# A change to a kernel

A Trainium2 kernel in raw Bass. Each change is traced through the code before it is run; then its result is given, and at the end why.

## The inputs

From the reference program:

~~~python
D_MODEL = 2048
BATCH = 1
SEQ = 256
DEPTH = 1
DEC_BATCH = 8
DEC_SEQ = 4
PAST_LEN = 2048
PAGE_SIZE = 128
SSM_EXPAND = 2
D_INNER = SSM_EXPAND * D_MODEL
HEAD_DIM = 64
SSM_HEADS = D_INNER // HEAD_DIM
N_GROUPS = 8
HEADS_PER_GROUP = SSM_HEADS // N_GROUPS
D_STATE = 128
CONV_WIDTH = 4
CONV_DIM = D_INNER + 2 * N_GROUPS * D_STATE
CHUNK = 128
S5_WIDTH = D_MODEL
S5_GROUP = 16
S5_GROUPS = S5_WIDTH // S5_GROUP
S5_STATE = 64
D_FF = ((8 * D_MODEL // 3 + 255) // 256) * 256
EPS = 1e-6
OFF_XBC = D_INNER
OFF_DT = OFF_XBC + CONV_DIM
OFF_U = OFF_DT + SSM_HEADS
OFF_GA = OFF_U + S5_WIDTH
OFF_GB = OFF_GA + D_MODEL
IN_DIM = OFF_GB + D_MODEL
kernel_name = 'hybrid_ssd_s5_gated_decoder_step'
~~~

The reference program's inputs, by name, type and shape:

~~~text
x_prompt: float32 [1, 256, 2048]
x_sample: float32 [8, 4, 2048]
state_ssm: float32 [1, 8, 64, 64, 128]
state_conv: float32 [1, 8, 3, 6144]
state_s5_re: float32 [1, 8, 128, 64]
state_s5_im: float32 [1, 8, 128, 64]
norm_mix_pre: float32 [1, 2048]
norm_mix_post: float32 [1, 2048]
norm_ffn_pre: float32 [1, 2048]
norm_ffn_post: float32 [1, 2048]
w_in: float32 [1, 2048, 16448]
conv_w: float32 [1, 4, 6144]
conv_b: float32 [1, 6144]
dt_bias: float32 [1, 64]
a_log: float32 [1, 64]
d_ssm: float32 [1, 64]
norm_ssm: float32 [1, 4096]
w_ssm_out: float32 [1, 4096, 2048]
s5_lambda_re: float32 [1, 128, 64]
s5_lambda_im: float32 [1, 128, 64]
s5_log_dt: float32 [1, 128]
s5_b_re: float32 [1, 128, 64, 16]
s5_b_im: float32 [1, 128, 64, 16]
s5_c_re: float32 [1, 128, 16, 64]
s5_c_im: float32 [1, 128, 16, 64]
s5_d: float32 [1, 2048]
w_glu: float32 [1, 2048, 4096]
w_out: float32 [1, 2048, 2048]
w_ffn_up: float32 [1, 2048, 11264]
w_ffn_down: float32 [1, 5632, 2048]
~~~

## The kernel

This version passes the check below. Parts that the changes do not touch are left out, as marked.

~~~python
from contextlib import ExitStack
import numpy as np
import concourse.bass as bass
from concourse import mybir
F32 = mybir.dt.float32
F32R = mybir.dt.float32r
ALU = mybir.AluOpType
ACT = mybir.ActivationFunctionType
ds = bass.ds
P = 128
D_MODEL = 2048
SEQ = 256
# ... lines 13 to 82 left out
SHARED = {
# ... lines 84 to 100 left out
    'ya_stored': ('prompt_state_stored', 128), 'gate_stored': ('conv_stored', 768), 'mix_normed': ('off1_scaled', 8),
# ... lines 102 to 108 left out
    'rstd2_spread': ('heads_ready', 8 + 16), 'rstd2_ready': ('xdt_ready', 24), 'f_scaled': ('conv_rows_ready', 8),
    'fw_ready': ('y_rounded', 32), 'f_turned': ('cb_masked', 8), 'fT_copied': ('btok_ready', 8),
    'r_product': ('conv_tapped', 144), 'r_copied': ('conv_in_ready', 48), 't_product': ('conv_rows', 48),
# ... lines 112 to 136 left out
def build(nc, a, o):
# ... lines 138 to 196 left out
    cnew, at = sb("cnew", [P, 6, 27], F32, at)
# ... lines 198 to 215 left out
    cout, at = sb("cout", [27, 768], F32, at)
# ... lines 217 to 258 left out
    assert used["ln5"][0] >= used["cacc"][0] and at <= used["cnew"][0]
# ... lines 260 to 300 left out
    with ExitStack() as ctx:
        acc = [ctx.enter_context(nc.psum_tensor(f"acc{i}", [P, 512], F32)) for i in range(4)]
        side = [ctx.enter_context(nc.psum_tensor(f"side{i}", [P, 512], F32)) for i in range(4)]
        s0, s1, s2, s3 = side
# ... lines 305 to 307 left out
        def sem(name):
            name, _ = SHARED.get(name, (name, 0))
            if name not in sems:
                sems[name] = ctx.enter_context(nc.semaphore(name))
            return sems[name]
# ... lines 313 to 321 left out
        def wait(eng, name, v):
            if not isinstance(v, int) or v > 0:
                eng.wait_ge(*reach(name, v))
# ... lines 325 to 329 left out
        def front(i):
            return (s2, s3) if i % 2 == 0 else (s0, s1)
# ... lines 332 to 336 left out
        def groups_stored(eng):
            eng.wait_ge(sem("conv_stored"), 96 * NG)
# ... lines 339 to 343 left out
        def _(sp):
# ... lines 345 to 360 left out
                return w[kc * 512:(kc + 1) * 512, :].rearrange("(t p) n -> p t n", p=P)
            def rows2(w, kc):
                return w[kc * 512:(kc + 1) * 512, :].rearrange("(t p) (s n) -> p t s n", p=P, s=2)
            st = a['state_ssm'][0].rearrange("b (g h) p n -> g b (h p) n", g=NG)
            so = o['ssm_sample'][0].rearrange("b (g h) p n -> g b (h p) n", g=NG)
            def unit(v, g, u):
                i, h = u // 2, u % 2
                return v[g, 4 * h:4 * h + 4, i * P:(i + 1) * P, :].rearrange("b q n -> q b n")
            po = o['ssm_prompt'][0, 0].rearrange("(g h) p n -> g (h p) n", g=NG)
            cs_in = a['state_conv'][0].rearrange("b k c -> (b k) c")
            cs_out = o['conv_sample'][0].rearrange("b k c -> (b k) c")
            cp_out = o['conv_prompt'][0, 0]
            def conv_history(n):
                wait(sp, "history_turned", n)
                wait(sp, "h0_read", n * 8 - 8)
                sp.dma_start(cst[:, 0:P], cs_in[:, ds(n * P + D_INNER, P)]).then_inc(sem("history_landed"), 16)
                sp.dma_start(cst[:, P:2 * P], cs_in[:, ds(n * P + (D_INNER + NG * NS), P)]).then_inc(sem("history_landed"), 16)
                sp.dma_start(cst[:, 2 * P:], cs_in[:, ds(n * 512, 512)]).then_inc(sem("history_landed"), 16)
            def conv_store(n):
                sp.wait_ge(sem("conv_rows_ready"), n + 1)
                for dst, r0, r1 in ((cp_out, 0, 3), (cs_out, 3, 27)):
                    sp.dma_start(dst[:, ds(n * P + D_INNER, P)], cout[r0:r1, 0:P]).then_inc(sem("conv_stored"), 16)
                    sp.dma_start(dst[:, ds(n * P + (D_INNER + NG * NS), P)], cout[r0:r1, P:2 * P]).then_inc(sem("conv_stored"), 16)
                    sp.dma_start(dst[:, ds(n * 512, 512)], cout[r0:r1, 2 * P:]).then_inc(sem("conv_stored"), 16)
            def acs_load(n, k):
                v = abc[:, 2 * k:2 * k + 2, :].rearrange("p h t -> p (h t)")
                src = acs_dram.rearrange("(g h) t -> g (h t)", g=NG)[ds(n, 1), 2 * k * T:(2 * k + 2) * T]
                sp.dma_start(v, src.to_broadcast([P, 2 * T])).then_inc(sem("acs_landed"), 16)
            def decay_load(n):
                src = eac_dram.rearrange("(g i h) t -> h g i t", g=NG, h=2)
                for h in range(2):
# ... lines 392 to 398 stand in the diff
                        wait(sp, "h0_updated", g * 8)
                        wait(sp, "off2_added", g)
                        decay_load(g)
                if ssd and conv and t in (18, 19, 20, 21):
                    if t == 18:
                        sp.wait_ge(sem("y2_ready"), g + 1)
                    acs_load(g + 1, t - 18)
                if conv and t == 2:
                    conv_history(g + 1)
                if not ssd:
                    return
                if 6 <= t < 10:
                    u = t - 6
                    if not isinstance(g, int) or g > 0:
                        sp.wait_ge(h0_stored[u], g * 32)
                    sp.dma_start(h0[:, u], unit(st, g, u)).then_inc(h0_landed[u], 16)
                if t == 15:
                    sp.wait_ge(sem("prompt_state_ready"), g + 1)
                    sp.dma_start(po[g].rearrange("(i q) n -> q i n", q=P), pout[:, :].rearrange("q (i n) -> q i n", i=4)).then_inc(sem("prompt_state_stored"), 16)
                if 18 <= t < 22 or 23 <= t < 27:
                    u = t - 18 - t // 23
                    sp.wait_ge(sem("h0_updated"), g * 8 + (u + 1))
                    sp.dma_start(unit(so, g, u), h0[:, u % 4]).then_inc(h0_stored[u % 4], 16)
                if 19 <= t < 23:
                    u = t - 15
                    sp.wait_ge(h0_stored[u % 4], g * 32 + 16)
                    sp.dma_start(h0[:, u % 4], unit(st, g, u)).then_inc(h0_landed[u % 4], 16)
            def group_chunk(t, g):
                j, kc, n = (t - 8) // 4, (t - 8) % 4, g + 1
                c, q = chunk_at(g, t), quarter(g, t)
                if j == 0:
# ... lines 430 to 477 left out
            def lambda_load():
                sp.wait_ge(sem("conv_out"), 6 * NG)
                sp.wait_ge(sem("conv_rows_turned"), NG)
# ... lines 481 to 485 left out
            def s5_states_load(k):
                sp.wait_ge(sem("h0_read"), 8 * NG)
                sp.wait_ge(sem("prompt_state_stored"), 16 * NG)
                sp.wait_ge(sem("conv_stored"), 96 * NG)
                v = a[('state_s5_re', 'state_s5_im')[k]][0].rearrange("b (g p) n -> g p b n", g=2)
                for g2 in range(2):
                    sp.dma_start(sn5[:, k, :, g2 * S5N:(g2 + 1) * S5N], v[g2]).then_inc(sem("s5_states_landed"), 16)
            def c_load(k, g2):
                sp.wait_ge(sem("y2_ready"), NG)
                wait(sp, "c_landed", 32 * k)
                v = a[('s5_c_re', 's5_c_im')[k]][0].rearrange("(g b p) c n -> g (p c) b n", g=2, p=8)[g2]
                sp.dma_start(cn5[:, k, :, g2 * S5N:(g2 + 1) * S5N], v).then_inc(sem("c_landed"), 16)
            def u_chunk(c, k, kc):
                col = OFF_U + U_ORDER[k] * 256
                load(c, c // 4, c % 4, rows(w_in, kc)[:, :, col:col + 256])
            def u2_load(q, e):
                if q == 0:
                    sp.wait_ge(*reach("bbar_ready", 1))
                sp.wait_ge(sem("u_stored"), 16 * (2 * q + 2))
                wait(sp, "u2_landed", 256 * q)
                for j in range(4):
                    src = u_dram.rearrange("(g p e c) (j k) -> e j g c p k", g=2, e=2, c=S5C, j=4)[e, j][:, :, q * 8:(q + 1) * 8]
                    r = e * 64 + j * 16
                    dst = u2[r:r + 16, q * 16:(q + 1) * 16, :].rearrange("c (p g) k -> c g p k", g=2)
                    for g2 in range(2):
                        sp.dma_start(dst[:, g2], src[g2]).then_inc(sem("u2_landed"), 16)
            def y_load(q):
                sp.wait_ge(sem("y5_stored"), 16 * 16 * (q + 1))
                wait(sp, "yt_landed", 32 * q)
                for h in range(2):
                    src = y5_dram.rearrange("(h i p) t -> h p i t", h=2, p=P)[h, :, 2 * q:2 * q + 2, :]
                    sp.dma_start(yt5[:, 4 * q + 2 * h:4 * q + 2 * h + 2, :], src).then_inc(sem("yt_landed"), 16)
            for t in range(28):
                c = chunk_at(7, t)
                if t < 8:
                    g2_chunk(t, c, c // 4, 6)
# ... lines 522 to 528 stand in the diff
            for z in range(SLOTS):
                c = C_TAIL + z
                if z < 8:
                    g2_chunk(z, c, c // 4, 7)
                elif z < GATE0:
                    u_chunk(c, 5 + (z - U_LATE) // 4, z % 4)
                else:
                    k, kc = (z - GATE0) // 4, z % 4
                    load(c, c // 4, kc, rows(w_in, kc)[:, :, OFF_GA + k * 256:OFF_GA + (k + 1) * 256])
                if z in (1, 3):
                    c_load(1, z // 2)
                if z in (4, 5):
                    s5_states_load(z - 4)
                for q, first in enumerate((12, 14, 20, 28)):
                    if z in (first, first + 1):
                        u2_load(q, z - first)
                if z == SCAN0 + 3:
                    sp.wait_ge(sem("q_matrices"), 16)
                    v = a['s5_d'].rearrange("o (g p e c) -> o e g p c", g=2, e=2, c=S5C)
                    for e in range(2):
                        dst = dd5[64 * e:64 * e + 64, :, :].rearrange("x (p g) c -> x g p c", g=2)
                        for g2 in range(2):
                            sp.dma_start(dst[:, g2], v[:, e, g2].to_broadcast([64, PAIRS // 2, S5C])).then_inc(sem("skip_landed"), 16)
                for q in range(4):
                    if z == out_slot(2 * q + 1) + 9:
                        y_load(q)
            def mix_load(k, b):
                for w in range(3):
                    sp.dma_start(mixb[:, b, w, :], mix_dram[:, w, ds(k, 1), :].rearrange("p o t -> p (o t)")).then_inc(sem(f"mix_landed{b}"), 16)
            def glu_chunks(k):
# ... lines 559 to 679 left out
        def _(act):
            copy = lambda out, in_, **k: nc.scalar.activation(out, in_, ACT.Copy, **k)
            act.dma_start(vraw[0:16, 2, :], a['norm_mix_pre'][0].rearrange("(i p) -> i p", p=P)).then_inc(sem("pre_landed"), 16)
            def split(c, q, slot, n=1024):
# ... lines 684 to 686 left out
                copy(w_hi[:, slot, 0:n], raw[:, slot, 0:n]).then_inc(hi_ready, 1)
# ... lines 688 to 698 left out
            for i in range(KT):
                act.wait_ge(sem("x_turned"), i + 1)
                copy(h_hi[:, i, :], x_bank[i % 6][:, 0:T], scale=vec[:, N_PRE + i:N_PRE + i + 1]).then_inc(sem("h_rounded"), 1)
# ... lines 702 to 705 left out
            def conv_in(k, n, c_last, par):
# ... lines 707 to 713 left out
                copy(craw[:, b, 3:3 + SEQ], src[:, 0:SEQ])
                row = craw[:, b, SEQ + 3:XR].rearrange("p (b t) -> p b t", t=7)
                copy(row[:, :, 3:7], src[:, SEQ:T].rearrange("p (b t) -> p b t", t=DL))
                copy(row[:, :, 0:3], hist[:, k, :].rearrange("p (b t) -> p b t", t=3)).then_inc(sem("conv_in_ready"), 1)
                act.wait_ge(sem("conv_in_ready"), n * 6 + (k + 1))
                act.wait_ge(sem("conv_vectors"), n + 1)
                nc.scalar.activation(cacc[:, b, :], craw[:, b, 0:XO], ACT.Identity, bias=gcv[:, 0, k:k + 1],
                                     scale=gcv[:, 1, k:k + 1]).then_inc(sem("conv_tap0"), 1)
            def conv_tanh(k, n):
                act.wait_ge(sem("conv_tapped"), n * 18 + 3 * (k + 1))
                nc.scalar.activation(cth[:, k % 2, :], cacc[:, k % 2, :], ACT.Tanh).then_inc(sem("conv_tanh"), 1)
            def z_tanh(k, n, c_last, par):
                act.wait_ge(multiplied, c_last + 1)
                wait(act, "z_done", n * 4 + (k - 1))
                if k < 2:
                    act.wait_ge(sem("conv_out"), n * 6 + 6)
                nc.scalar.activation(th[:, k % 2, :], acc_of(par, 11 + k // 2)[k % 2][:, 0:T], ACT.Tanh, scale=0.5).then_inc(sem("z_tanh"), 1)
            def seg_exp(c, g):
                act.wait_ge(sem("seg_clamped"), g * 3 + (c + 1))
                t0, n = TOK[c]
                v = abc[0:n, :, t0:t0 + n]
                nc.scalar.activation(v, v, ACT.Exp).then_inc(sem("seg_exp"), 1)
            def side_work(t, g, par, ssd, conv, part="both"):
                n = g + 1
                c0 = chunk_at(g, 0)
                if ssd and part != "conv":
                    for k in (2, 3) if t == 0 else ():
                        z_tanh(k, g, c0 - 1 if not (isinstance(g, int) and g == 0) else C_IT0 - 1, 1 - par)
                    if t == 1:
                        act.wait_ge(sem("b_turned"), g + 1)
                        copy(btok[:, 0:2, :], s0[:, 0:256].rearrange("p (c n) -> p c n", c=2))
# ... lines 745 to 750 stand in the diff
                        copy(xws[64:96, :], offe[0:32, :]).then_inc(sem("xws_rounded"), 1)
                    if t == 7:
                        act.wait_ge(sem("ht_ready"), g + 1)
                        copy(ht[:, :], s1[:, :]).then_inc(sem("ht_copied"), 1)
                    if t == 9:
                        act.wait_ge(sem("prompt_state"), g + 1)
                        wait(act, "prompt_state_stored", g * 16)
                        copy(pout[:, :], s3[:, :]).then_inc(sem("prompt_state_ready"), 1)
                    for u in (H0_TURNS[t - 1], H0_TURNS[t - 1] + 1) if t - 1 in H0_TURNS else ():
                        act.wait_ge(sem("h0_turned"), g * 8 + (u + 1))
                        if u >= 2:
                            act.wait_ge(sem("h0_read"), g * 8 + (u - 1))
                        copy(h0t[:, u % 2, :], (s3 if u % 2 == 0 else s1)[:, :]).then_inc(sem("h0t_copied"), 1)
                    if t == 22:
                        act.wait_ge(sem("h0_read"), g * 8 + 8)
                        copy(ht[:, :], s0[:, :]).then_inc(sem("read_copied"), 1)
                    if t == 24:
                        act.wait_ge(sem("y_gated"), g + 1)
                        if not (isinstance(g, int) and g == 0):
                            act.wait_ge(multiplied, chunk_at(g, 8))
                        for i in range(4):
                            copy(y_hi[:, i, :], yb[:, i, :], scale=gnv[:, 0, i:i + 1]).then_inc(sem("y_rounded"), 1)
                    if t == 27:
                        act.wait_ge(sem("y_split"), g * 4 + 4)
                        nc.scalar.activation(yb[:, :, :], yb[:, :, :], ACT.Square).then_inc(sem("y_squared"), 1)
                if conv and part != "ssd":
                    if t == 5:
                        act.wait_ge(sem("history_turned"), n + 1)
                        wait(act, "conv_in_ready", n * 6)
                        copy(hist[:, :, :], s0[:, 0:144].rearrange("p (k b) -> p k b", k=6)).then_inc(sem("history_ready"), 1)
                        act.wait_ge(sem("history_ready"), n + 1)
                    for j in range(3):
                        if t in (12 + 4 * j, 13 + 4 * j):
                            conv_in(2 * j + t % 4, n, chunk_at(g, 11 + 4 * j), par)
                        if t in (14 + 4 * j, 15 + 4 * j):
                            conv_tanh(2 * j + t % 4 - 2, n)
                    if t in (24, 25, 27):
# ... lines 788 to 798 stand in the diff
            copy(dtT[:, :], acc[0][0:HEADS, 0:T]).then_inc(sem("dt_copied"), 1)
            for t in range(8, 28):
                split_at(-1, t)
                if t == 9:
                    side_work(5, -1, 1, False, True)
                    act.wait_ge(sem("dt_biased"), 1)
                    nc.scalar.activation(dw[:, 1, :], dw[:, 0, :], ACT.Abs).then_inc(sem("dt_act"), 1)
                    act.wait_ge(sem("dt_act"), 1)
                    nc.scalar.activation(dw[:, 2, :], dw[:, 1, :], ACT.Exp, scale=-1.0).then_inc(sem("dt_act"), 1)
                    nc.scalar.activation(rowv[:, 1, :], rowv[:, 1, :], ACT.Exp).then_inc(sem("a_exp"), 1)
                    act.wait_ge(sem("dt_u"), 1)
                    nc.scalar.activation(dw[:, 4, :], dw[:, 3, :], ACT.Ln).then_inc(sem("dt_act"), 1)
                if t == 12:
                    act.wait_ge(sem("acs_turned"), 1)
                    copy(acsT[:, :], s1[0:HEADS, 0:T]).then_inc(sem("acs_copied"), 1)
                    nc.scalar.activation(eacT[:, :], s1[0:HEADS, P:T], ACT.Exp).then_inc(sem("acs_copied"), 1)
                    act.wait_ge(sem("acs_copied"), 2)
                    act.dma_start(acs_dram, acsT[:, :]).then_inc(sem("acs_stored"), 16)
                    act.dma_start(eac_dram, eacT[:, :]).then_inc(sem("acs_stored"), 16)
                if t == 14:
                    act.wait_ge(sem("dec_raw"), 1)
                    nc.scalar.activation(tokv[:, DEC:CDEC + 1, :], tokv[:, DEC:CDEC + 1, :], ACT.Exp).then_inc(sem("dec_ready"), 1)
                side_work(t, -1, 1, False, True)
            for x in (0, 1):
                side_work(x, 0, 0, True, True)
            for t in range(8, 28):
                split_at(0, t)
                for x in STEPS0[t]:
                    side_work(x, 0, 0, True, True, "both" if x < 8 else "ssd")
                side_work(t, 0, 0, True, True, "conv")
# ... lines 829 to 834 left out
            def u_copy(k, m):
# ... lines 836 to 838 left out
                copy(uo[:, m, :].rearrange("p (j k) -> p j k", j=DL),
# ... lines 840 to 847 left out
            def norm(k, scale, eps, summed=None):
                act.wait_ge(*reach(*(summed or ("squares_summed", min(k, 3)))))
                act.activation(rstd[:, :], s0[:, 0:T], ACT.Sqrt, scale=scale, bias=eps1[:, eps:eps + 1]).then_inc(sem("rms_ready"), 1)
# ... lines 851 to 853 left out
            def c_copies(k):
                for h in range(2):
                    act.wait_ge(sem("c_turned"), 2 * k + h + 1)
                    copy(ct5[:, k, 32 * h:32 * h + 32, :], (s2 if h == 0 else s3)[:, :].rearrange("p (g c) -> p g c", c=S5C), scale=(1.0, -1.0)[k]).then_inc(sem("c_ready"), 1)
            def s5_parameters(t):
                if t == 9:
# ... lines 860 to 862 left out
                    copy(lam[:, :, :], s0[:, 0:3 * PAIRS].rearrange("p (k g) -> p k g", k=3)).then_inc(sem("lam_ready"), 1)
# ... lines 864 to 874 left out
                if t == 33:
                    act.wait_ge(*reach("s5_states_turned", 2))
                    for k in range(2):
                        copy(st5[:, 64:72, k, :], (s1 if k == 0 else s0)[:, :].rearrange("p (b g) -> p b g", b=DB)).then_inc(sem("s5_states_ready"), 1)
# ... lines 879 to 897 left out
            def p_copy(i, k):
# ... lines 899 to 902 left out
                copy(pw5[:, k, :, :], front(i)[k][:, :].rearrange("p (r m) -> p r m", m=P)).then_inc(sem("p_ready"), 1)
            def inputs_copy(i, part):
# ... lines 905 to 912 left out
                for e in range(2):
                    src = (back(i)[e] if part == 0 else front(i)[1 - e])[:, 0:2 * n * NK].rearrange("p (r c k) -> p c r k", c=2, k=NK)
                    copy(states[:, e, :, r0:r0 + n, :], src[:, :, :, 0:63])
                    copy(ends[:, e, :, r0:r0 + n, :], src[:, :, :, 63:72]).then_inc(sem("p_copied"), 1)
            def t_block(i):
# ... lines 918 to 921 left out
                for j in range(DL):
                    src = gs5[:, i * PB:i * PB + PB, :] if j == 3 else                         (s2, s3)[i % 2][:, (2 - j) * P:(3 - j) * P].rearrange("p (g c) -> p g c", c=S5C)
                    last = copy(tbd[:, i % 2, :, 16 * j:16 * j + 16], src)
                last.then_inc(sem("tbd_ready"), 1)
            def t_copy(i, h):
                act.wait_ge(*reach("t_product", i * 2 + (h + 1)))
                p0 = i * PB + 4 * h
                copy(u2[:, p0:p0 + 4, :], (s0, s1)[h][:, 0:4 * NK].rearrange("p (g k) -> p g k", k=NK)).then_inc(sem("t_copied"), 1)
            def states_lay(i):
# ... lines 931 to 933 left out
                copy(so5[:, i % 2, :, :, :].rearrange("p c g k -> p c k g"), st5[:, :, :, i * PB:i * PB + PB].rearrange("p k c g -> p c k g")).then_inc(sem("states_laid"), 1)
# ... lines 935 to 954 left out
            def v_round(j):
                act.wait_ge(sem("y5_product"), 16)
                act.wait_ge(*reach("s5_scanned", 1))
                for i in (2 * j, 2 * j + 1):
                    act.wait_ge(*reach("gelu_out", i + 1))
                    copy(v_hi[:, feature_tile(i), :], yt5[:, i, :]).then_inc(sem("v_rounded"), 1)
            def finals_copy(n):
                act.wait_ge(*reach("s5_finals_turned", n + 1))
                m = 4 if n < 4 else 2
                copy(fo5[:, 4 * n:4 * n + m, :], side[n % 4][0:PAIRS, 0:m * P].rearrange("p (b n) -> p b n", n=P)).then_inc(sem("fo_copied"), 1)
# ... lines 965 to 1015 left out
            def glu(k, b):
# ... lines 1017 to 1022 left out
                copy(mg_hi[:, ds(k, 1), :].rearrange("p o t -> p (o t)"), gl[:, b, 1, :]).then_inc(sem("glu_rounded"), 1)
# ... lines 1024 to 1034 left out
            def rows_copy(k, b, s_turned, s_copied, dst, packed=False):
# ... lines 1036 to 1039 left out
                copy(dst[:, 0:2, cols], b0[:, :].rearrange("p (c n) -> p c n", c=2))
# ... lines 1041 to 1045 left out
                copy(samples, b1[0:32, 0:256]).then_inc(sem(s_copied), 1)
# ... lines 1047 to 1070 left out
            def h2_round(j):
                for i in range(4 * j, 4 * j + 4):
                    act.wait_ge(*reach("x1_turned", i + 1))
                    copy(h_hi[:, i, :], turn_bank[i % 6][:, 0:T], scale=vec[:, N_FPRE + i:N_FPRE + i + 1]).then_inc(sem("h2_rounded"), 1)
# ... lines 1075 to 1100 left out
            copy(rstd[:, :], s3[:, 0:T]).then_inc(sem("rstd2_ready"), 1)
            def up(k, b, ahead=0):
# ... lines 1103 to 1108 left out
                copy(f_hi[:, ds(k, 1), :].rearrange("p o t -> p (o t)"), fg[:, b, 2, :]).then_inc(sem("f_rounded"), 1)
# ... lines 1110 to 1131 left out
        def _(dve):
# ... lines 1133 to 1139 left out
            for k, c in enumerate((2, 0, 1)):
# ... lines 1141 to 1146 left out
                if k == 1:
                    dve.wait_ge(sem("vec_turned"), 1)
                    dve.tensor_copy(vec[:, 0:16], s0[:, 0:16]).then_inc(vs, 1)
# ... lines 1150 to 1164 left out
            def conv_taps(k, n):
                b = k % 2
                dve.wait_ge(sem("conv_in_ready"), n * 6 + (k + 1))
                wait(dve, "conv_rows_turned", n)
                dve.tensor_copy(cnew[:, k, 0:3], craw[:, b, SEQ:SEQ + 3])
                row = craw[:, b, SEQ + 3:XR].rearrange("p (b t) -> p b t", t=7)
                dve.tensor_copy(cnew[:, k, 3:27].rearrange("p (b t) -> p b t", t=3), row[:, :, 4:7]).then_inc(sem("conv_rows"), 1)
# ... lines 1172 to 1211 left out
            def skip(c, bank, g, par):
                t0, n = TOK[c]
                for i in range(4):
                    last = stt(yb[:, i, t0:t0 + n], xc[:, par, 2 + i, t0:t0 + n], gnv[:, 1, i:i + 1],
                               bank[:, i * n:(i + 1) * n], ALU.mult, ALU.add)
# ... lines 1217 to 1224 left out
            def side_work(t, g, par, ssd, conv, part="both"):
                n = g + 1
                if ssd and part != "conv":
# ... lines 1228 to 1236 left out
                    if t == 1:
                        dve.wait_ge(sem("cb_ready"), g + 1)
                        tt(cbm[:, 0:SEQ].rearrange("s (c q) -> s c q", c=2), s1[:, 0:SEQ].rearrange("s (c q) -> s c q", c=2),
                           bc(tri[:, :], 2, 1), ALU.mult)
                        tt(cbm[0:32, SEQ:T], s1[0:32, SEQ:T], btri[:, :], ALU.mult).then_inc(sem("cb_masked"), 1)
                        dve.wait_ge(sem("x01_turned"), g + 1)
                        for c in range(2):
                            tt(by_head(xdt[:, c, :]), by_head((s2, s3)[c][:, :]), bc(gtv[:, DT + c, :], HD, 2),
# ... lines 1245 to 1253 left out
                    if t == 4:
                        dve.wait_ge(sem("x2_turned"), g + 1)
                        tt(by_head(xdt[0:32, 2, :]), by_head(s3[0:32, :]), bc(gtv[0:32, DT + 2, :], HD, 2),
# ... lines 1257 to 1273 left out
                    if t == 9:
                        dve.wait_ge(sem("y0_ready"), g + 1)
                        wait(dve, "y_summed", g * 3)
                        skip(0, s2, g, par)
                    if t == 11:
# ... lines 1279 to 1281 left out
                        tt(offe[:, :].rearrange("p (i q) -> p i q", i=4), s1[:, :].rearrange("p (i q) -> p i q", i=4),
                           ee[:, :, 0:P], ALU.mult).then_inc(sem("off1_scaled"), 1)
                        dve.wait_ge(sem("y1_ready"), g + 1)
                        skip(1, s2, g, par)
# ... lines 1286 to 1291 left out
                    if t == 12:
                        dve.wait_ge(sem("y2_ready"), g + 1)
                        skip(2, s0, g, par)
# ... lines 1295 to 1297 left out
                    if t - 1 in H0_PRODUCT:
                        u = H0_PRODUCT[t - 1]
                        dve.wait_ge(sem("h0_product"), g * 8 + (u + 1))
                        for r in range(4):
                            q = P + DL * (4 * (u % 2) + r) + DL - 1
                            last = stt(h0[:, u % 4, r, :], h0[:, u % 4, r, :], ee[:, u // 2, q:q + 1],
                                       s2[:, r * P:(r + 1) * P], ALU.mult, ALU.add)
                        last.then_inc(sem("h0_updated"), 1)
                    if t == 23:
                        dve.wait_ge(sem("off2_ready"), g + 1)
                        tt(offe[:, 0:P].rearrange("p (i q) -> p i q", i=4), s0[:, 0:P].rearrange("p (i q) -> p i q", i=4),
# ... lines 1309 to 1321 left out
                if conv and part != "ssd":
# ... lines 1323 to 1345 left out
            dve.tensor_copy(vec[:, 16:64], s0[:, 16:64]).then_inc(vs, 1)
            ts(vec[:, 64:304], s0[:, 64:304], 0.5, None, ALU.mult).then_inc(vs, 1)
            dve.tensor_copy(vec[:, 304:352], s0[:, 304:352]).then_inc(vs, 1)
# ... lines 1349 to 1366 left out
            for t in range(8, 28):
                split_at(-1, t)
                if t == 8:
                    dve.wait_ge(sem("dt_turned"), 1)
                    tt(dw[:, 0, 0:128].rearrange("p (c h) -> p c h", c=2), s1[:, 0:128].rearrange("p (c h) -> p c h", c=2),
                       bc(rowv[:, 0, :], 2, 1), ALU.add)
                    tt(dw[0:32, 0, 128:192], s1[0:32, 128:192], rowv[0:32, 0, :], ALU.add).then_inc(sem("dt_biased"), 1)
# ... lines 1374 to 1389 left out
                if t == 12:
                    dve.wait_ge(sem("acs_ready"), 1)
                    dve.tensor_copy(tokv[:, ACS:ACS + 2, :], s2[:, 0:128].rearrange("p (c h) -> p c h", c=2))
                    link(dve.tensor_copy(tokv[0:32, ACS + 2, :], s2[0:32, 128:192]))
                    tt(tokv[:, DEC:DEC + 2, :], s3[:, 0:128].rearrange("p (c h) -> p c h", c=2), tokv[:, ACS:ACS + 2, :], ALU.subtract)
                    tt(tokv[0:32, DEC + 2, :], s3[0:32, 128:192], tokv[0:32, ACS + 2, :], ALU.subtract)
                    dve.tensor_copy(tokv[:, CDEC, :], s3[:, 64:128]).then_inc(sem("dec_raw"), 1)
# ... lines 1397 to 1400 left out
            for t in range(8, 28):
                split_at(0, t)
                for x in STEPS0[t]:
                    side_work(x, 0, 0, True, True, "both" if x < 8 else "ssd")
# ... lines 1405 to 1542 left out
            def y_add(i):
                dve.wait_ge(*reach("t_copied", i * 2 + 2))
                for g2 in range(2):
                    dve.wait_ge(sem("y5_product"), i * 2 + (g2 + 1))
                    bank = ((s0, s1), (s2, s3))[i % 2][g2]
                    v = u2[:, i * PB:i * PB + PB, :].rearrange("p (r g) k -> p g r k", g=2)[:, g2]
                    tt(v, v, bank[:, 0:4 * NK].rearrange("p (g k) -> p g k", k=NK), ALU.add).then_inc(sem("s5_y_copied"), 1)
# ... lines 1550 to 1788 left out
        def _(pe):
            mm = pe.matmul
            one = dict(start=True, stop=True)
            def turn(out, in_):
                k = in_.shape[0]
                return pe.transpose(out, in_, ident[0:k, 0:k])
# ... lines 1795 to 1811 left out
            for r in range(WARM):
                mm(s2[:, 0:P], ones[:, :], ident[:, :], **one)
                if r == WARM - 10:
                    pe.wait_ge(sem("pre_landed"), 16)
                    turn(s0[:, 0:16], vraw[0:16, 2, :]).then_inc(sem("vec_turned"), 1)
            def x_turns(j):
                pe.wait_ge(sem("x_scales"), 3 + j)
                tiles = range(4 * j, 4 * j + 4)
                for tile_set in [(i,) for i in tiles] if j == 0 else (tiles,):
                    for i in tile_set:
                        if i >= 6:
                            pe.wait_ge(sem("h_ready"), i - 5)
                        for c, (t0, n) in enumerate(TOK[:2]):
                            turn(x_bank[i % 6][:, t0:t0 + n], xnat[0:n, c, i * P:(i + 1) * P])
                    for i in tile_set:
                        turn(x_bank[i % 6][:, SEQ:T], xnat[0:T - SEQ, 2, i * P:(i + 1) * P]).then_inc(sem("x_turned"), 1)
            def history(n):
                pe.wait_ge(sem("history_landed"), n * 48 + 48)
                for k in range(6):
                    if k == 0:
                        mm(s0[:, 0:24], cst[:, 0:P], ident[0:24, 0:24], **one)
                    else:
                        last = turn(s0[:, k * 24:(k + 1) * 24], cst[:, k * P:(k + 1) * P])
                last.then_inc(sem("history_turned"), 1)
            x_turns(0)
            for c in range(4):
                if c < 3:
                    x_turns(c + 1)
                if c == 2:
                    pe.wait_ge(sem("params_landed"), 16 * 11)
                    for src, n, col in ((2, 112, 0), (0, 96, 112), (1, 96, 208), (3, 48, 304)):
                        last = turn(s0[:, col:col + n], vraw[0:n, src, :])
# ... lines 1844 to 1846 left out
            def dt_turns():
                pe.wait_ge(sem("dt_copied"), 1)
                for c, (t0, n) in enumerate(TOK):
                    last = turn(s1[0:n, c * HEADS:(c + 1) * HEADS], dtT[:, t0:t0 + n])
                last.then_inc(sem("dt_turned"), 1)
            def running_sums():
                pe.wait_ge(sem("dta_ready"), 1)
                for c, (t0, n) in enumerate(TOK):
                    dta = tokv[0:n, DTA + c, :]
                    mm(s2[0:n, c * HEADS:(c + 1) * HEADS], tri[:, :] if c < 2 else btri[:, :], dta, **one)
                    last = mm(s3[0:n, c * HEADS:(c + 1) * HEADS], ones[:, :] if c < 2 else bones[:, :], dta, **one)
                last.then_inc(sem("acs_ready"), 1)
                for c, (t0, n) in enumerate(TOK):
                    last = mm(s1[0:HEADS, t0:t0 + n], tokv[0:n, DTA + c, :], tri[:, :] if c < 2 else btri[:, :], **one)
                last.then_inc(sem("acs_turned"), 1)
            def freed_for(l, g):
                if isinstance(g, int) and g == -1:
                    if l == 9:
                        pe.wait_ge(sem("dt_copied"), 1)
                elif isinstance(g, int) and g == 0:
                    if l == 8:
                        pe.wait_ge(sem("z_done"), 2)
                    if l == 9:
                        pe.wait_ge(sem("z_done"), 4)
                else:
                    if l < 2:
                        pe.wait_ge(sem("z_done"), g * 4 + (2 + 2 * l))
                    elif l < 10:
                        pe.wait_ge(sem("ya_added"), g * 16 + (2 * (l - 1) - 16))
                if l >= 10:
                    if isinstance(g, int) and g == 7:
                        pe.wait_ge(sem("u_ready"), 2 * (l - 9))
                    else:
                        pe.wait_ge(sem("conv_in_ready"), g * 6 + (6 + 2 * (l - 9)))
            def within(bank, c, g):
                t0, n = TOK[c]
                pe.wait_ge(sem("m_ready"), g * 3 + (c + 1))
                for j in range(HG):
                    r = 64 * (j % 2)
                    last = mm(bank[r:r + 64, (j // 2) * n:(j // 2 + 1) * n], xdt[0:n, c, j * HD:(j + 1) * HD],
                              abc[0:n, j, t0:t0 + n], **one)
                return last
            def side_work(t, g, par, ssd, conv, part="both"):
                n = g + 1
                bT, cT = xc[:, par, 0, :], xc[:, par, 1, :]
# ... lines 1892 to 1898 stand in the diff
                        last.then_inc(sem("b_turned"), 1)
                        for c, (t0, m) in enumerate(TOK):
                            last = mm(s1[0:m, t0:t0 + m], bT[:, t0:t0 + m], cT[:, t0:t0 + m], **one)
                        last.then_inc(sem("cb_ready"), 1)
                        for c in range(2):
                            for i in range(4):
                                last = turn((s2, s3)[c][:, i * P:(i + 1) * P], xc[:, par, 2 + i, c * P:(c + 1) * P])
                        last.then_inc(sem("x01_turned"), 1)
                    if t == 3:
                        pe.wait_ge(sem("btok_ready"), g + 1)
                        pe.wait_ge(sem("xdt_ready"), g * 3 + 2)
# ... lines 1910 to 1917 stand in the diff
                        within(s2, 0, g).then_inc(sem("y0_ready"), 1)
                    if t == 8:
                        for i in range(4):
                            v = s3[:, i * P:(i + 1) * P]
                            mm(v, xw[:, 3, i * P:(i + 1) * P], btok[:, 0, :], start=True, stop=False)
                            last = mm(v, xw[:, 1, i * P:(i + 1) * P], btok[:, 1, :], start=False, stop=True)
                        last.then_inc(sem("prompt_state"), 1)
                        pe.wait_ge(sem("ht_copied"), g + 1)
                        for i in range(4):
                            last = mm(s1[:, i * P:(i + 1) * P], ht[:, i * P:(i + 1) * P], cT[:, P:SEQ], **one)
                        last.then_inc(sem("off1_ready"), 1)
                    if t == 10:
                        pe.wait_ge(sem("y_skip"), g * 3 + 1)
                        within(s2, 1, g).then_inc(sem("y1_ready"), 1)
                        if conv:
                            pe.wait_ge(sem("history_ready"), n + 1)
                        if not conv:
                            pe.wait_ge(*reach("lam_ready", 1))
                        within(s0, 2, g).then_inc(sem("y2_ready"), 1)
                    if t in H0_TURNS:
                        for u in (H0_TURNS[t], H0_TURNS[t] + 1):
                            pe.wait_ge(h0_landed[u % 4], g * 32 + 16 * (u // 4 + 1))
                            if u == 0:
                                pe.wait_ge(sem("prompt_state_ready"), g + 1)
                            if u == 1:
                                pe.wait_ge(sem("off1_scaled"), g + 1)
                            if u >= 2:
                                pe.wait_ge(sem("h0t_copied"), g * 8 + (u - 1))
                            for r in range(4):
                                last = turn((s3 if u % 2 == 0 else s1)[:, r * P:(r + 1) * P], h0[:, u % 4, r, :])
                            last.then_inc(sem("h0_turned"), 1)
                    if t in H0_READS:
                        for u in (H0_READS[t], H0_READS[t] + 1):
                            i, h = u // 2, u % 2
                            if u == 0:
                                pe.wait_ge(sem("cm_ready"), g + 1)
                                pe.wait_ge(sem("y_skip"), g * 3 + 3)
                            pe.wait_ge(sem("h0t_copied"), g * 8 + (u + 1))
                            for r in range(4):
                                last = mm(s0[32 * r:32 * r + 32, i * P:(i + 1) * P], cm[:, 4 * h + r, :],
                                          h0t[:, u % 2, r * P:(r + 1) * P], start=h == 0, stop=h == 1)
                            last.then_inc(sem("h0_read"), 1)
                    if t in H0_PRODUCT:
                        u = H0_PRODUCT[t]
                        if u == 0:
                            pe.wait_ge(sem("y_skip"), g * 3 + 2)
                            pe.wait_ge(sem("bm_ready"), g + 1)
                            pe.wait_ge(sem("xws_ready"), g + 1)
                        else:
                            pe.wait_ge(sem("h0_updated"), g * 8 + u)
                        i, h = u // 2, u % 2
                        mm(s2[:, :], xws[:, i * P:(i + 1) * P],
                           bm[:, 4 * h:4 * h + 4, :].rearrange("s b n -> s (b n)"), **one).then_inc(sem("h0_product"), 1)
                    if t == 22:
                        pe.wait_ge(sem("read_copied"), g + 1)
                        for i in range(4):
                            last = mm(s0[:, 32 * i:32 * i + 32], ht[:, i * P:(i + 1) * P], sel[:, :], **one)
                        last.then_inc(sem("off2_ready"), 1)
# ... lines 1976 to 1990 stand in the diff
                    freed_for(l, g)
                kc = t % 4
                chunk(chunk_at(g, t), kc, (par + l) % 2, h_hi, h_lo, range(4 * kc, 4 * kc + 4), kc == 0, kc == 3)
            def g2_chunk(t, g, par):
                freed_for(t, g)
                chunk(chunk_at(g, t), t % 4, (par + t) % 2, y_hi, y_lo, range(4), True, True,
                      split=g * 4 - 3 if t == 0 else None)
            for t in range(8, 28):
                if t == 9:
                    dt_turns()
                    pe.wait_ge(sem("vec_ready"), 4)
                    history(0)
                if t == 12:
                    running_sums()
                group_chunk(t, -1, 1)
                side_work(t, -1, 1, False, True)
            for x in (0, 1):
                side_work(x, 0, 0, True, True)
            for t in range(8, 28):
                group_chunk(t, 0, 0)
                for x in STEPS0[t]:
                    side_work(x, 0, 0, True, True, "both" if x < 8 else "ssd")
                side_work(t, 0, 0, True, True, "conv")
            def iteration(g, par):
                for t in range(28):
                    if t < 8:
                        g2_chunk(t, g, par)
                    else:
                        group_chunk(t, g, par)
                    side_work(t, g, par, True, True)
            for g in range(1, 7):
                iteration(g, g % 2)
            def sum_squares():
                mm(s0[:, 0:T], ones[:, :], sst[:, :], **one).then_inc(sem("squares_summed"), 1)
            def c_turns(k):
                for b in range(8):
                    last = turn((s2 if b < 4 else s3)[:, (b % 4) * P:(b % 4 + 1) * P], cn5[:, k, b, :])
                    if b % 4 == 3:
                        last.then_inc(sem("c_turned"), 1)
            def s5_parameters(t):
                if t == 8:
                    pe.wait_ge(*reach("lambda_landed", 64))
                    pe.wait_ge(*reach("ldt_spread", 1))
                    for k in range(3):
                        last = turn(s0[:, k * PAIRS:(k + 1) * PAIRS], ln5[:, k, :])
                    last.then_inc(sem("lam_turned"), 1)
                if t == 27:
                    pe.wait_ge(*reach("c_landed", 32))
                    pe.wait_ge(sem("h0_updated"), 8 * NG)
                    pe.wait_ge(sem("h0t_copied"), 8 * NG)
# ... lines 2041 to 2045 left out
                if t == 32:
                    pe.wait_ge(sem("s5_states_landed"), 64)
                    pe.wait_ge(sem("off2_scaled"), NG)
                    for k in range(2):
                        for b in range(DB):
                            last = turn((s1 if k == 0 else s0)[:, b * PAIRS:(b + 1) * PAIRS], sn5[:, k, b, :])
# ... lines 2052 to 2068 left out
            def q_turn(i):
# ... lines 2070 to 2074 left out
                for k in range(2):
                    for r in range(4):
                        last = turn(front(i)[k][:, r * P:(r + 1) * P], (qc, qc2)[i % 2][:, k, 2 * r:2 * r + 2, :].rearrange("p e m -> p (e m)"))
# ... lines 2078 to 2091 left out
            def responses_turn(i):
                pe.wait_ge(*reach("r_copied", i + 1))
                for g2 in range(2):
                    last = turn(front(i)[0][:, (2 + g2) * P:(3 + g2) * P], rt5[:, g2, :])
                last.then_inc(sem("g_product"), 1)
            def inputs(i, part):
# ... lines 2098 to 2104 left out
                for r in range(3) if part == 0 else (3,):
                    for k in range(2):
                        at_ = (2 * (r % 3) + k) * NK
                        for e in range(2):
                            rows = slice(64 * e, 64 * e + 64)
                            bank = back(i)[e] if part == 0 else front(i)[1 - e]
                            for g2 in range(2):
                                cols = slice(64 * g2, 64 * g2 + 64)
                                last = mm(bank[cols, at_:at_ + NK], pw5[rows, k, r, cols], u2[rows, i * PB + 2 * r + g2, :], **one)
                last.then_inc(sem("p_product"), 1)
            def t_shift(i):
# ... lines 2116 to 2120 left out
                for k in range(3):
                    last = mm((s2, s3)[i % 2][:, k * P:(k + 1) * P], sh5[:, k, :],
                              gs5[:, i * PB:i * PB + PB, :].rearrange("p g c -> p (g c)"), **one)
                last.then_inc(sem("t_shifted"), 1)
            def t_products(i):
                pe.wait_ge(sem("tbd_ready"), i + 1)
                wait(pe, "t_copied", i * 2)
                for h in range(2):
                    for p in range(4 * h, 4 * h + 4):
                        for e in range(2):
                            rows = slice(64 * e, 64 * e + 64)
                            last = mm((s0, s1)[h][rows, (p % 4) * NK:(p % 4 + 1) * NK], tbd[rows, i % 2, p, :], u2[rows, i * PB + p, :], **one)
                    last.then_inc(sem("t_product"), 1)
            def s5_out(i):
                q, banks = (qc, qc2)[i % 2], ((s0, s1), (s2, s3))[i % 2]
# ... lines 2136 to 2149 left out
            def finals_turn(n):
# ... lines 2151 to 2155 left out
                for m in range(4 if n < 4 else 2):
                    k, b = (4 * n + m) // 9, (4 * n + m) % 9
                    last = turn(side[n % 4][0:PAIRS, m * P:(m + 1) * P], fin5[:, k, b, :])
# ... lines 2159 to 2219 left out
            def rows_turn(src, b0, b1):
                for m in range(2):
                    for c, (t0, n) in enumerate(TOK):
                        bank = b0[0:n, c * 256 + m * P:c * 256 + (m + 1) * P] if c < 2 else b1[0:n, m * P:(m + 1) * P]
                        last = turn(bank, src[:, m, t0:t0 + n])
# ... lines 2225 to 2265 left out
            def x1_turns(j):
# ... lines 2267 to 2272 left out
                for tile_set in [(i,) for i in tiles] if j == 0 else (tiles,):
                    for i in tile_set:
                        wait(pe, "h2_ready", i - 5)
                        for c, (t0, n) in enumerate(TOK[:2]):
                            turn(turn_bank[i % 6][:, t0:t0 + n], x1T[0:n, c, i * P:(i + 1) * P])
                    for i in tile_set:
                        turn(turn_bank[i % 6][:, SEQ:T], x1T[0:T - SEQ, 2, i * P:(i + 1) * P]).then_inc(sem("x1_turned"), 1)
# ... lines 2280 to 2291 left out
            def rstd_spread():
                pe.wait_ge(*reach("rstd_tokens", 2))
                for c, (t0, n) in enumerate(TOK):
                    last = mm(s3[:, t0:t0 + n], sx2[0:n, 5 + c:6 + c].to_broadcast([n, P]), ident[0:n, 0:n], **one)
# ... lines 2296 to 2334 left out
~~~

## The check

Each version is built for the chip and then run in the instruction-level simulator with its race detector on. The run must end, and the outputs must be finite and agree with the reference within bounds. A version can fail by a data race, a semaphore race, a deadlock, NaN or inf, wrong values, a read of memory that it has not written, or a refusal by the build. The simulator fills memory that was never written with NaN and refuses most reads of bytes that still belong to an earlier tile.

## Change 1, to the kernel above

~~~diff
--- before.py
+++ after.py
@@ -392,7 +392,7 @@
                     sp.dma_start(ee[64 * h:64 * h + 64, :, :],
                                  src[h, ds(n, 1), :, :].to_broadcast([64, 4, T - P])).then_inc(sem("decay_landed"), 16)
             def side_dmas(t, g, ssd, conv):
-                if ssd and t == 3:
+                if ssd and t == 12:
                     conv_store(g)
                 if ssd and t == 4:
                     if not (isinstance(g, int) and g == 0):
@@ -522,7 +522,7 @@
                 else:
                     u_chunk(c, (t - 8) // 4, t % 4)
                 side_dmas(t, 7, True, False)
-                if t == 9:
+                if t == 11:
                     lambda_load()
                 if t in (25, 27):
                     c_load(0, (t - 25) // 2)
@@ -745,6 +745,11 @@
                         copy(ht[0:32, 0:NS], s0[0:32, 256:384])
                         copy(bst[0:32, :], s0[0:32, 256:384])
                         copy(bst[32:64, :], s0[0:32, 256:384]).then_inc(sem("btok_ready"), 1)
+                    if t == 4:
+                        act.wait_ge(sem("conv_rows_turned"), g + 1)
+                        wait(act, "conv_stored", g * 96)
+                        copy(cout[:, 0:512], s2[0:27, :])
+                        copy(cout[:, 512:768], s1[0:27, 0:256]).then_inc(sem("conv_rows_ready"), 1)
                     if t == 5:
                         act.wait_ge(sem("xw_ready"), g * 4 + 4)
                         copy(xws[0:32, :], offe[0:32, :])
@@ -788,11 +793,6 @@
                         seg_exp((24, 25, 27).index(t), n)
                     if t in (24, 25):
                         z_tanh(t - 24, n, chunk_at(g, 23), par)
-                    if t == 26:
-                        act.wait_ge(sem("conv_rows_turned"), n + 1)
-                        wait(act, "conv_stored", n * 96)
-                        copy(cout[:, 0:512], s2[0:27, :])
-                        copy(cout[:, 512:768], s3[0:27, 0:256]).then_inc(sem("conv_rows_ready"), 1)
             for t in range(1, 4):
                 split(t + LEAD, (t + LEAD) // 4, (t + LEAD) % 4)
             act.wait_ge(multiplied, 4)
@@ -1892,7 +1892,6 @@
                 if ssd and part != "conv":
                     if t == 0:
                         wait(pe, "off2_scaled", g)
-                        wait(pe, "conv_rows_ready", n)
                         pe.wait_ge(sem("conv_out"), g * 6 + 6)
                         for c, (t0, m) in enumerate(TOK):
                             last = turn(s0[0:m, c * P:(c + 1) * P], bT[:, t0:t0 + m])
@@ -1910,8 +1909,14 @@
                         for i in range(4):
                             last = turn(s3[0:32, i * P:(i + 1) * P], xc[:, par, 2 + i, SEQ:T])
                         last.then_inc(sem("x2_turned"), 1)
+                        pe.wait_ge(sem("conv_rows"), g * 6 + 6)
+                        pe.wait_ge(sem("cb_masked"), g + 1)
+                        for k in range(6):
+                            v = s2[0:27, k * P:(k + 1) * P] if k < 4 else s1[0:27, (k - 4) * P:(k - 3) * P]
+                            last = turn(v, cnew[:, k, :])
+                        last.then_inc(sem("conv_rows_turned"), 1)
                     if t == 6:
-                        pe.wait_ge(sem("cb_masked"), g + 1)
+                        pe.wait_ge(sem("conv_rows_ready"), g + 1)
                         pe.wait_ge(sem("xw_ready"), g * 4 + 4)
                         pe.wait_ge(sem("xdt_ready"), g * 3 + 3)
                         mm(s1[:, :], btok[:, 0, :], xw[:, 0, :], **one).then_inc(sem("ht_ready"), 1)
@@ -1976,15 +1981,6 @@
                 if conv and part != "ssd":
                     if t == 3 and ssd:
                         history(n)
-                    if t == 25:
-                        pe.wait_ge(sem("conv_rows"), n * 6 + 6)
-                        if ssd:
-                            pe.wait_ge(sem("h0_updated"), g * 8 + 8)
-                            pe.wait_ge(sem("h0t_copied"), g * 8 + 7)
-                        for k in range(6):
-                            bank = s2 if k < 4 else s3
-                            last = turn(bank[0:27, (k % 4) * P:(k % 4 + 1) * P], cnew[:, k, :])
-                        last.then_inc(sem("conv_rows_turned"), 1)
             def group_chunk(t, g, par):
                 l = 8 + (t - 8) // 4
                 if t % 4 == 0:
~~~

### Trace

**Step 1. The diff, hunk by hunk.**
- SP: `conv_store(g)` moves from side step 3 to 12; it reads `cout` and increments `conv_stored`.
- SP tail: `lambda_load()` moves from t 9 to 11; it writes the `ln5` area.
- ACT: a new t 4 block (ssd part) waits `conv_rows_turned` g+1 and `conv_stored` 96g, then copies `s2[0:27,:]` and `s1[0:27,0:256]` into `cout`.
- ACT: the t 26 block (conv part, n, s2/s3) goes.
- PE t 0: `wait(pe, "conv_rows_ready", n)` goes.
- PE t 3: six turns of `cnew` into s2 and s1, behind `conv_rows` 6g+6 and `cb_masked` g+1. At t 6 the `cb_masked` wait becomes `conv_rows_ready` g+1.
- PE t 25: the old turns go, with waits `conv_rows`, `h0_updated` 8g+8 and `h0t_copied` 8g+7.

**Step 2. Shapes and contents.** Each `cnew[:, k, :]` is 128 x 27, so its transpose is 27 x 128. For k 0..3 the columns are s2 0:512; k 4 gives `s1[0:27, 0:128]`, k 5 gives `s1[0:27, 128:256]`. ACT copies 512 columns, then 256, into a `cout` of [27, 768], all fp32. Source and destination are legal: ACT reads PSUM and writes SBUF. The order of the six parts is unchanged, and group g's rows are stored by `conv_store(g)`. The values match.

**Step 3. Counts.** The old blocks ran for n = 0..7, from g = -1 to 6. The new ones run for g = 0..7 in the ssd part. `conv_rows_turned` and `conv_rows_ready` still end at 8, and `conv_stored` at 768. The SHARED offsets ('f_scaled' at 8, 'gate_stored' at 768, 't_product' on `conv_rows` at 48) still hold.

**Step 4. `cnew` reuse.** Can DVE overwrite `cnew` before PE reads it? `conv_taps` has `wait(dve, "conv_rows_turned", n)`. For n=1 it needs 1, given by PE at g 0, step 3. For n=4 it needs 4, from g 3, step 3. The last, n=7, needs 7 from g 6. PE reads after `conv_rows` 6g+6, and DVE cannot add the next six before that read. Both directions are ordered.

**Step 5. `cout` reuse.** At g=0 the wait of zero is skipped and nothing was stored. At g=3 ACT waits 288, the six DMAs of each of groups 0..2 at 16 each; at g=7 it waits 672. `conv_store(g)` waits `conv_rows_ready` g+1, so no DMA of group g can help fill the 96g count. The full count means landed data, as the Trainium skill's "DMA: Bandwidth & Descriptors" states. No semaphore race follows.

**Step 6. s1 and s2 at step 3.** s2 holds x of chunk 0, read by DVE into `xdt`; PE has waited `xdt_ready` 3g+2 just above. s1 holds CB; its readers are the two DVE masks, and the last increments `cb_masked`, waited before the turns. Lines 1245 to 1253 are hidden. After the turns, the next PE writes to s1 and s2 are at step 6 (`ht_ready`, `within(s2, 0, g)`), behind `conv_rows_ready` g+1, carried by ACT's second copy. The skill page "PSUM" makes two engines in one bank and quadrant an error; DVE's step 4 read is s3, `history(n)` writes s0, and ACT reads s2 and s1. These are apart.

**Step 7. The removed waits, s1 and s3.** At step 0 of the next group PE writes s0, s1, s2, s3. The last ACT readers of s3 and s1 are the `h0t` copies for u=6 and u=7. PE waits `h0t_copied` 8g+8 itself at `H0_READS` u=7. s0 keeps `off2_scaled`. Closed for these three.

**Step 8. The removed waits, s2.** DVE's u=7 update reads s2; products wait only to 8g+7. What orders that read before the next `turn` into s2? `H0_PRODUCT` is hidden. Step 0 waits `off2_scaled` for the previous group (DVE step 23) and `conv_out` 6g+6, whose ACT consumer stands at step 24. Further, PE issues `g2_chunk(0, g, par)` before `side_work(0, ...)`, with `split=g*4-3`, tied to `y_split`. ACT rounds y at step 24 and waits for four `y_split` at step 27, so the DVE splits lie between. The old step 25 wait suggests the last product is by step 24 or 25, so its update is by 25 or 26. The skill page "PSUM" calls the VectorE queue strict FIFO, and "VectorE: DVE Perf Modes" warns that an unheld next op may start early and that same-engine reads after writes need a wait. Here a read precedes a later completion that passes through further waits on ACT's `y_rounded`. The closing is strong but rests partly on hidden lines.

**Step 9. First group.** At g=0, step 0, removing `conv_rows_ready` 1 also drops an ACT ordering: ACT reads s1 for `acsT` and `eacT` at t 12. `conv_out` 6 needs the sixth `conv_tanh`, issued by ACT at t 23, after ACT waited `acs_copied` 2 at t 12. DVE's reads of s2 and s3 at t 12 also precede it. Covered.

**Step 10. Deadlock, steady groups.** PE step 3 needs DVE step 1 and the previous iteration's `conv_rows`. ACT step 4 needs PE step 3 and DMAs issued at SP step 12 of the previous group. PE step 6 needs ACT step 4. SP step 12 needs ACT step 4. Nothing points forward. For g=0, `STEPS0` is hidden, but ACT's `hist` copy at x=5 has to precede `conv_in` at t 12, and steps come before the conv part within one t. So x=3 and 4 come before the first `conv_taps(0, 1)`.

**Step 11. Deadlock, tail.** `s5_parameters` has PE at t 8 waiting `lambda_landed`, and step 10 of g=7 waits `lam_ready`. Does SP reach t 11 while PE stands at 8? The slot argument `c % 4` suggests four raw slots, so loading chunk 11 needs chunk 7 to be split. ACT splits `t + LEAD` ahead, so that happened by step 7. Side DMAs at 9 wait `h0_stored[3]` for earlier groups, and 10 and 11 hold no wait. `lambda_load` itself needs `conv_rows_turned` 8, from PE step 3. It goes through, and `conv_store(7)` follows at 12. The body of `load` is hidden.

**Step 12. Aliased areas.** `ln5` ends at or below `cnew` by the assert, and waits for `conv_rows_turned`. `s5_states_load` waits 96*NG, issued at t 12, before z 4. `c_load` waits `y2_ready` NG, later than PE's step 6. Other overlays are not printed.

**Step 13. Weighing.** No certain fault appears. The riskiest new access is the step 0 turn into s2 without `h0_updated` 8g+8; `off2_scaled`, `conv_out` and the `y_split` wait of `g2_chunk` close it. If that failed it would be a PSUM race. The forecast is a pass.

Verdict before the run: it passes the check (chance of passing: 82 in 100).

### Result

The version passed the check. It also gave the right result on a Trainium2 chip.

## Why change 1 passed

A near version failed with a data race:

~~~text
PsumBankConflict: PSUM bank conflict (core 0): Activation READ(side0) and the earlier PE WRITE(side0) both use PSUM bank 4, partitions 0-31, and nothing orders them: the earlier instruction is PE instruction #689 and engine Activation is only synchronized with PE instructions through #683.
Prior Instruction I-12087 :  PE Matmult out=[dt.float32@side0_set+120:[[512, 128], [1, 24]]] in=[dt.float32@ident_49_set:[[128, 24], [1, 24]], dt.float32@cst_95_set+640:[[768, 24], [1, 128]]] start_tensor_calc=True stop_tensor_calc=True is_transpose=True tile_size=(32, 128) tile_position=(0, 0)  update:S[history_turned]++1
[cut]
~~~

From that version to this one:

~~~diff
--- before.py
+++ after.py
@@ -750,5 +750,5 @@
                         wait(act, "conv_stored", g * 96)
                         copy(cout[:, 0:512], s2[0:27, :])
-                        copy(cout[:, 512:768], s0[0:27, 256:512]).then_inc(sem("conv_rows_ready"), 1)
+                        copy(cout[:, 512:768], s1[0:27, 0:256]).then_inc(sem("conv_rows_ready"), 1)
                     if t == 5:
                         act.wait_ge(sem("xw_ready"), g * 4 + 4)
@@ -1911,11 +1911,11 @@
                         last.then_inc(sem("x2_turned"), 1)
                         pe.wait_ge(sem("conv_rows"), g * 6 + 6)
+                        pe.wait_ge(sem("cb_masked"), g + 1)
                         for k in range(6):
-                            v = s2[0:27, k * P:(k + 1) * P] if k < 4 else s0[0:27, (k - 2) * P:(k - 1) * P]
+                            v = s2[0:27, k * P:(k + 1) * P] if k < 4 else s1[0:27, (k - 4) * P:(k - 3) * P]
                             last = turn(v, cnew[:, k, :])
                         last.then_inc(sem("conv_rows_turned"), 1)
                     if t == 6:
                         pe.wait_ge(sem("conv_rows_ready"), g + 1)
-                        pe.wait_ge(sem("cb_masked"), g + 1)
                         pe.wait_ge(sem("xw_ready"), g * 4 + 4)
                         pe.wait_ge(sem("xdt_ready"), g * 3 + 3)
~~~

The fragile place is PE step 3. Right after the six `cnew` turns, `history(n)` writes s0 columns 0:144. The only PE semaphore that ACT's step 4 copies wait for is `conv_rows_turned`, which covers nothing after the sixth turn.

The near version put parts 4 and 5 in `s0[0:27, 256:512]`. Its message names PE #689, a transpose at `side0_set+120` from `cst_95_set+640` that updates `history_turned`. That is k = 5 of `history` (5 x 24 = 120, 5 x 128 = 640). ACT was synchronized only through #683, which is likely the last `cnew` turn, since `history` issues six instructions. The reader's own line is cut off, but the message calls it an Activation read of side0, and the second `cout` copy is the only such read that the repair takes away. The columns were disjoint, but the message and the skill's PSUM page both judge by bank and 32-partition quadrant.

This version reads `s1[0:27, 0:256]`, a bank that `history` never touches. s1 has its own reader, the DVE masks of step 1, so `pe.wait_ge(sem("cb_masked"), g + 1)` now stands before the turns. The next printed PE writes to s1 and s2, at step 6, wait for `conv_rows_ready` g+1, which ACT's second copy increments.

The trace in hindsight. The forecast was right. Step 6 decided it: "`history(n)` writes s0, and ACT reads s2 and s1", with `cb_masked` before the turns and `conv_rows_ready` at step 6. The counts hold: 8 x 96 = 768, 3 x 96 = 288, 7 x 96 = 672, and the sixth `conv_tanh` falls at t 23. Step 8 rested on the unprinted `H0_PRODUCT` and `chunk` body, and step 13's "close it" said more than step 8 had shown. Steps 10 and 11 rested on the unprinted `STEPS0` and `load`. The pass settles these doubts for the simulator: no race on s2 at step 0 and no deadlock in the first group or the tail. The chip run gave the right result, which does not by itself prove every order.

To carry over. When PSUM scratch work moves to another step, list every later write by the producing engine to the same bank and quadrant, disjoint columns included, until the reader's semaphore is awaited. Then check that the new bank's earlier readers are awaited before the first write.
